# A change to a kernel

A Trainium2 kernel in Tile. Each change is traced through the code before it is run; then its result is given, and at the end why.

## The inputs

From the reference program:

~~~python
D_MODEL = 1024
BATCH = 1
SEQ = 512
DEPTH = 1
DEC_BATCH = 8
DEC_SEQ = 4
PAST_LEN = 4096
PAGE_SIZE = 128
A_WIDTH = D_MODEL // 2
A_HEAD_K = 128
A_HEADS = A_WIDTH // A_HEAD_K
A_HEAD_V = A_WIDTH // A_HEADS
A_CHUNK = 64
B_WIDTH = D_MODEL // 2
B_HEAD = 64
B_HEADS = B_WIDTH // B_HEAD
DECAY_LORA = 64
AAA_LORA = 64
GATE_LORA = 128
D_FF = 4 * D_MODEL
NORM_EPS = 1e-6
HGRN_NORM_EPS = 1e-5
GN_EPS = 64e-5
DECAY_SCALE = 0.6065306597126334
A_COLS = 4 * A_WIDTH
B_COLS = 3 * B_WIDTH + DECAY_LORA + AAA_LORA + GATE_LORA
GATE_COLS = 2 * D_MODEL
IN_COLS = A_COLS + B_COLS + GATE_COLS
kernel_name = "hgrn2_rwkv7_gated_hybrid_step"
_first_inputs = setup_inputs
_narrow_inputs = setup_inputs
~~~

The reference program's inputs, by name, type and shape:

~~~text
x_prompt: float32 [1, 512, 1024]
x_sample: float32 [8, 4, 1024]
state_hgrn: float32 [1, 8, 4, 128, 128]
state_wkv: float32 [1, 8, 8, 64, 64]
state_shift: float32 [1, 8, 1024]
norm_mix_g: float32 [1, 1024]
w_in: float32 [1, 1024, 5888]
mu_shift: float32 [1, 1792]
w_decay0: float32 [1, 512]
w_decay_up: float32 [1, 64, 512]
a0: float32 [1, 512]
w_aaa_up: float32 [1, 64, 512]
w_gate_up: float32 [1, 128, 512]
k_k: float32 [1, 512]
k_a: float32 [1, 512]
r_k: float32 [1, 8, 64]
ln_x_w: float32 [1, 512]
ln_x_b: float32 [1, 512]
lb_logits: float32 [2, 512]
hgrn_norm_w: float32 [1, 512]
w_a_out: float32 [1, 512, 1024]
w_b_out: float32 [1, 512, 1024]
w_out: float32 [1, 1024, 1024]
norm_mlp_g: float32 [1, 1024]
w_up: float32 [1, 1024, 4096]
w_down: float32 [1, 4096, 1024]
norm_final_g: float32 [1024]
~~~

## The kernel

This version passes the check below. Parts that the changes do not touch are left out, as marked.

~~~python
from contextlib import ExitStack
import concourse.bass as bass
import concourse.tile as tile
from concourse import mybir
from concourse._compat import with_exitstack
from concourse.masks import make_identity
F32 = mybir.dt.float32
F32R = mybir.dt.float32r
BF16 = mybir.dt.bfloat16
I32 = mybir.dt.int32
AF = mybir.ActivationFunctionType
ALU = mybir.AluOpType
AX = mybir.AxisListType
D = 1024
SEQ = 512
NB = 8
NT = 4
NSMP = NB * NT
TOK = SEQ + NSMP
COLS = TOK + NB
HALF = TOK // 2
BHALF = COLS // 2
BCUT = 256
A0 = 0
B0 = 2048
G0 = 3840
DSC = 0.6065306597126334
NORM_EPS = 1e-6
HGRN_EPS = 1e-5
GN_EPS = 64e-5
NS_X = 28
NS_Y = 12
NS_O = 12
NS_M = 43
NST = 4
NKEEP = 2
TORD = (1, 0, 3, 2, 4)
STARTUP = "s0 t01 n01 s1 t11 s2 t00 t10 n00 s3 t41 t21 t40 w n10 n11 t20 s4 n21 t30 n20 t31 n30 n40 n41 n31"
WPOS = 1
SQV = (1, 0, 0, 1, 1)
LOP = (1, 1, 1, 1, 1, 0, 1, 1, 1, 0)
PQ, LQ, ZQ, TQ = 0, 0, 1, 0
POOL_LO = 1
PULL = 5
NPB = 9
NPX, NPY = 8, 9
ORDER = """l0 l1 k1 c1 v1 +lo k0 c0 r0 v0 c2 r3 r1 +rw0 v3 q0 =25 f0 i0 i3 g0 +hg0 f1 i1 g1 k3 q1 +hg1 v2 G8 k2 G10
r2 +rw1 +rs =34 i2 g3 q2 G2 G1 f2 f3 =52 q3 G3 =93 G7 g2 +hs +hg3x G13 G4 G11 G15 G9 G12 G5 G6 G14 =56 +hg2 G0"""
def bc(ap, axis, n):
    sh = list(ap.shape)
    sh.insert(axis, n)
    return ap.unsqueeze(axis).to_broadcast(sh)
@with_exitstack
def hybrid_step(ctx: ExitStack, tc: tile.TileContext, i, o):
    nc = tc.nc
    V, A, P, T = nc.vector, nc.scalar, nc.gpsimd, nc.tensor
    DQ = nc.scalar
    QS = nc.sync, nc.scalar, nc.gpsimd
    uid = [0]
    def nm(s):
        uid[0] += 1
        return f"{s}{uid[0]}"
    const = ctx.enter_context(tc.tile_pool(name="const", bufs=1))
    small = ctx.enter_context(tc.tile_pool(name="small", bufs=2))
    pipe = ctx.enter_context(tc.tile_pool(name="pipe", bufs=3))
    dram = ctx.enter_context(tc.tile_pool(name="dram", bufs=1, space=bass.MemoryType.DRAM))
    psd = ctx.enter_context(tc.tile_pool(name="psd", bufs=3, space=bass.MemoryType.PSUM))
    pystack, pxstack = ExitStack(), ExitStack()
    psy = pystack.enter_context(tc.tile_pool(name="psy", bufs=2, space=bass.MemoryType.PSUM))
    pse = pxstack.enter_context(tc.tile_pool(name="pse", bufs=1, space=bass.MemoryType.PSUM))
    psr = pxstack.enter_context(tc.tile_pool(name="psr", bufs=1, space=bass.MemoryType.PSUM))
    op = ctx.enter_context(tc.tile_pool(name="op", bufs=NS_O))
    yp_ = ctx.enter_context(tc.tile_pool(name="yp", bufs=NS_Y))
    hstack = ExitStack()
    hp = hstack.enter_context(tc.tile_pool(name="hp", bufs=1))
    krp = hstack.enter_context(tc.tile_pool(name="krp", bufs=2))
    xp_ = hstack.enter_context(tc.tile_pool(name="xp", bufs=NS_X))
    def S(n, dt=F32, name="s"):
        return xp_.tile([128, 552], dt, tag="x", name=nm(name))[:, 0:n]
    def Y(n, dt=F32, name="y"):
        return yp_.tile([128, 552], dt, tag="y", name=nm(name))[:, 0:n]
    def O(n, dt=F32, name="o"):
        return op.tile([128, 552], dt, tag="o", name=nm(name))[:, 0:n]
    def ph(name="ph"):
        return psd.tile([128, 512], F32, tag="d", name=nm(name))
    def pe(name="pe"):
        return pse.tile([128, 2, 512], F32, tag="e", name=nm(name))
    def pr(name="pr"):
        return psr.tile([128, 512], F32, tag="r", name=nm(name))
    def py(name="py"):
        return psy.tile([128, 512], F32, tag="y", name=nm(name))
    class Lane:
        def __init__(self, S, two, one):
            self.S, self.two, self.one, self.work = S, two, one, []
    turn = [0]
    def one_x(name):
        turn[0] ^= 1
        return pe(name)[:, 0] if turn[0] else pr(name)
    def two_x(name):
        t = pe(name)
        return [t[:, 0], t[:, 1]]
    LX = Lane(S, two_x, one_x)
    LY = Lane(Y, lambda name: [py(name), py(name)], py)
    def mm(out, lhsT, rhs, start=True, stop=True):
        T.matmul(out, lhsT, rhs, start=start, stop=stop)
    def act(out, in_, func=AF.Copy, **kw):
        A.activation(out=out, in_=in_, func=func, **kw)
    def tt(out, a, b, op, eng=None):
        (eng or V).tensor_tensor(out=out, in0=a, in1=b, op=op)
    def stt(out, a, s, b, op0, op1):
        V.scalar_tensor_tensor(out=out, in0=a, scalar=s, in1=b, op0=op0, op1=op1)
    def tsc(out, a, s1, op0, s2=None, op1=ALU.bypass, eng=None):
        (eng or V).tensor_scalar(out=out, in0=a, scalar1=s1, scalar2=s2, op0=op0, op1=op1)
    def rsq(x, scale=None, eps=None):
        n, m = x.shape
        y, t = (small.tile([128, 16], F32, tag=f"rs{e}", name=nm("rs"))[0:n, 0:m] for e in range(2))
        if scale is not None:
            tsc(x, x, scale, ALU.mult, eps, ALU.add)
        tsc(y.bitcast(I32), x.bitcast(I32), 1, ALU.arith_shift_right)
        tsc(y.bitcast(I32), y.bitcast(I32), -1.0, ALU.mult, 1597463007.0, ALU.add)
        for it in range(3):
            tt(t, y, y, ALU.mult)
            stt(t, t, -0.5, x, ALU.mult, ALU.mult)
            stt(x if it == 2 else y, t, 1.5, y, ALU.add, ALU.mult)
    ident = const.tile([128, 128], F32, name="ident")
    make_identity(nc, ident)
    eps_n = const.tile([128, 1], F32, name="eps_n")
# ... lines 128 to 130 left out
    def split(st):
        w = W()
        w.hi = pipe.tile([128, 1024], F32R, tag="whi", name=nm("whi"))
        w.lo = pipe.tile([128, 1024], F32R, tag="wlo", name=nm("wlo"), bufs=2)
        act(w.hi, st)
        tt(w.lo, st, w.hi.bitcast(F32), ALU.subtract)
        return w
    def load8(src, c):
        st = pipe.tile([128, 1024], F32, tag="stage", name=nm("st"), bufs=NST)
        nc.sync.dma_start(out=st.rearrange("p (k c) -> p k c", k=8),
                          in_=src[:, c:c + 128].rearrange("(k p) c -> p k c", p=128))
        return st
    warm = small.tile([128, 1], F32, tag="warm", name="warm", bufs=1)
    act(warm, eps_n, AF.Sqrt)
    xin = {}
    gm_r = Y(128, name="gm_r")[0:8]
    gmix = const.tile([128, 8], F32, name="gmix")
# ... lines 148 to 165 left out
    h_hi = hp.tile([128, 8, COLS], F32R, name="h_hi")
    h_lo = hp.tile([128, 8, COLS], F32R, name="h_lo")
    xt_d = dram.tile([128, 8, TOK], F32, name="xt_d")
    ssx = small.tile([128, 16], F32, tag="ssx", name="ssx", bufs=1)
# ... lines 170 to 182 left out
        act(s_, s_, AF.Sqrt, scale=1.0 / D, bias=eps_n[0:n])
# ... lines 184 to 188 left out
    def transposed(t, e):
        n = 128 if t < 4 else NSMP + NB
        m = 128 if t < 4 else NSMP
        px = ph("pv_px").rearrange("p (k c) -> p k c", c=128)
        for k in range(4):
            T.transpose(px[:, k, 0:n], xin[t][e][0:n, 128 * k:128 * k + 128], ident[0:n, 0:n])
        xTs[t, e] = xT = Y(512, name="xT").rearrange("p (k c) -> p k c", k=4)
        act(xT[:, :, 0:n], px[:, :, 0:n])
        QS[TQ].dma_start(out=xt_d[:, 4 * e:4 * e + 4, 128 * t:128 * t + m], in_=xT[:, :, 0:m])
# ... lines 198 to 219 left out
        def __getattr__(self, name):
            def call(*a, **kw):
                return tc.keep_in_program_order(getattr(P, name)(*a, **kw))
            return call
    late = Late()
    ones = const.tile([128, 128], F32, name="ones")
    I2 = const.tile([128, 64], F32, name="I2")
    msk = const.tile([128, 2, 64], F32, name="msk")
    lmk = const.tile([128, 6, 32], F32, name="lmk")
    smk = const.tile([128, 64], F32, name="smk")
    bmk = const.tile([128, NB], F32, name="bmk")
    hm = const.tile([128, 2], F32, name="hm")
    mneg = const.tile([128, 1], F32, name="mneg")
# ... lines 233 to 280 left out
    rst64 = const.tile([128, SEQ], BF16, name="rst64")
    V.memset(rst64, 1.0)
    V.memset(rst64.rearrange("p (n w) -> p n w", w=64)[:, :, 0:1], 0.0)
    rst128 = const.tile([128, SEQ], BF16, name="rst128")
    V.memset(rst128, 1.0)
    V.memset(rst128.rearrange("p (n w) -> p n w", w=128)[:, :, 0:1], 0.0)
    rst4 = const.tile([128, 128], BF16, name="rst4")
# ... lines 288 to 293 left out
    prm = const.tile([128, nrow], F32, name="prm")
    pofs = {}
    r0 = 0
    for name, n in rows:
        src = i[name]
        if name == "r_k":
            flat = src.rearrange("l (a h) k -> (l a) (h k)", a=4)
        else:
            flat = src.rearrange("l (a k) -> (l a) k", k=128)
        QS[PQ].dma_start(out=prm_r[r0:r0 + n, :], in_=flat)
        pofs[name] = r0
        r0 += n
    pp = pr("pv_pp")
    T.transpose(pp[:, 0:nrow], prm_r, ident[0:nrow, 0:nrow])
# ... lines 308 to 311 left out
    def pv(name, j):
        return prm[:, pofs[name] + j:pofs[name] + j + 1]
    def load4(src, c):
        st = pipe.tile([128, 1024], F32, tag="stage", name=nm("st"), bufs=NST)
        nc.sync.dma_start(out=st.rearrange("p (k c) -> p k c", k=4),
                          in_=src[:, c:c + 256].rearrange("(k p) c -> p k c", p=128))
        return st
    def gemm(ps, w_hi, w_lo, x_hi, x_lo, n, first=True, last=True, late=0):
        K = len(w_hi)
        seq = [(w_hi, x_hi), (w_lo, x_hi), (w_hi, x_lo)]
        order = [(s, k) for s in range(3) for k in range(K - late)]
        order += [(s, k) for k in range(K - late, K) for s in range(3)]
        for s, k in order:
            w, x = seq[s]
            for j in range(2):
                mm(ps[:, j, 0:n], w[k], x[k][:, j * n:(j + 1) * n],
                   start=(first and s == 0 and k == 0), stop=(last and s == 2 and k == K - 1))
    def gemm_h(w_hi, w_lo, x_hi, x_lo, cuts, name):
        K = len(w_hi)
        res = []
        for a, b in zip(cuts, cuts[1:]):
            ps = ph(name)[:, 0:b - a]
            for s, (w, x) in enumerate([(w_hi, x_hi), (w_lo, x_hi), (w_hi, x_lo)]):
                for k in range(K):
                    mm(ps, w[k], x[k][:, a:b], s == 0 and k == 0, s == 2 and k == K - 1)
            res.append(ps)
        return res
    def in_unit(c, cuts=(0, HALF, TOK), w=None):
        w = w or split(load8(i["w_in"][0], c))
        wh = [w.hi[:, 128 * k:128 * k + 128] for k in range(8)]
        wl = [w.lo[:, 128 * k:128 * k + 128] for k in range(8)]
        return gemm_h(wh, wl, [h_hi[:, k] for k in range(8)], [h_lo[:, k] for k in range(8)], cuts, "in_unit_ps")
    def b_unit(jt):
        c = BCUT if jt >= 12 else BHALF
        ps = in_unit(B0 + 128 * jt, (0, c, COLS), pre if jt == 12 else None)
        U = O(552, name="U")
        act(U[:, 0:c], ps[0])
        act(U[:, c:COLS], ps[1])
        d = O(TOK, name="d")
        us, ds = (t_[:, SEQ:TOK].rearrange("p (b t) -> p b t", b=NB) for t_ in (U, d))
        tt(d[:, 1:SEQ], U[:, 0:SEQ - 1], U[:, 1:SEQ], ALU.subtract)
        P.tensor_scalar(out=d[:, 0:1], in0=U[:, 0:1], scalar1=-1.0, scalar2=0.0, op0=ALU.mult, op1=ALU.add)
        tt(ds[:, :, 1:NT], us[:, :, 0:NT - 1], us[:, :, 1:NT], ALU.subtract, P)
        tt(ds[:, :, 0], U[:, TOK:COLS], us[:, :, 0], ALU.subtract, P)
        xm = O(TOK, name="xm")
        stt(xm, d, pv("mu_shift", jt), U[:, 0:TOK], ALU.mult, ALU.add)
        return xm
    lw = S(512, name="lw")
    QS[LQ].dma_start(out=lw, in_=i["w_gate_up"][0])
    gwh, gwl = S(512, F32R, "lwh"), S(512, F32R, "lwl")
    act(gwh, lw)
    tt(gwl, lw, gwh.bitcast(F32), ALU.subtract)
    dwa = []
    for kind in range(2):
# ... lines 366 to 369 left out
        act(w, lw)
        r = slice(64 - 64 * kind, 128 - 64 * kind)
        tt(w[r], lw[r], w[r].bitcast(F32), ALU.subtract)
        dwa.append(w)
    def lora(kind, p):
        ps = pe("lora_ps")[:, :, 0:HALF]
        c = slice(128 * p, 128 * p + 128)
        if kind == 2:
            seq = [(gwh, gd_h), (gwl, gd_h), (gwh, gd_l)]
        else:
            r = slice(64 * kind, 64 * kind + 64)
            seq = [(dwa[kind], wa_h[kind]), (dwa[kind][r], wa_l[r])]
        for s_, (w, x) in enumerate(seq):
            for j in range(2):
                mm(ps[:, j], w[:, c], x[:, j * HALF:(j + 1) * HALF], s_ == 0, s_ == len(seq) - 1)
        return ps
    wa_l, gd_h, gd_l = (S(TOK, F32R, "lx") for _ in range(3))
    wa_h = [S(TOK, F32R, "lx") for _ in range(2)]
    def lora_in(kind):
        x = b_unit(12 + kind)
        if kind:
            act(x, x, AF.Tanh, scale=0.5)
            tsc(x, x, 0.5, ALU.mult, 0.5, ALU.add, eng=P)
            act(gd_h, x)
            tt(gd_l, x, gd_h.bitcast(F32), ALU.subtract)
            return
        act(x[0:64, :], x[0:64, :], AF.Tanh)
        xs = O(TOK, name="xs")
        for h in range(2):
            r, q = slice(64 * h, 64 * h + 64), slice(64 - 64 * h, 128 - 64 * h)
            act(wa_h[h][r], x[r])
            (nc.sync, DQ)[h].dma_start(out=xs[q], in_=x[r])
            act(wa_h[h][q], xs[q])
            tt(wa_l[r], x[r], wa_h[h][r].bitcast(F32), ALU.subtract)
    def h2(ap):
        return ap.rearrange("p (j n) -> p j n", j=2)
    KR, prep, fin = {}, set(), set()
    pcs = small.tile([128, 4, 8], F32, tag="pcs", name="pcs", bufs=1)
    bones = const.tile([128, 128], F32R, name="bones")
    bz = S(128, name="bz")
    P.memset(bz, 0.0)
    for h in range(2):
        P.memset(bz[64 * h:64 * h + 64, 64 * h:64 * h + 64], 1.0)
    act(bones, bz)
    zb_d = [dram.tile([4, 16, 32, 32], F32, name=f"zb_d{g}") for g in range(2)]
    xz_d = [dram.tile([4, 16, 32, 32], F32, name=f"xz_d{g}") for g in range(2)]
    gb_d = dram.tile([128, 4, TOK], F32, name="gb_d")
    bv, zb, Az, Ar, chan, VU, av, BE, yo = ({} for _ in range(9))
    zero = S(512, name="zero")
    P.memset(zero, 0.0)
    for g in range(2):
        QS[ZQ].dma_start(out=xz_d[g].rearrange("k b s t -> (k b s t)").rearrange("(p n) -> p n", p=128), in_=zero)
    gs = const.tile([128, 8, 4, NSMP], F32, name="gs")
    sa_d = dram.tile([128, 2, 2, TOK], F32, name="sa_d")
    def decay_and_a(p, sig, al):
        for e, (x, b) in enumerate(((sig, "w_decay0"), (al, "a0"))):
            act(h2(x), lora(e, p), AF.Tanh, scale=0.5, bias=pv(b, p))
            tsc(x, x, 0.5, ALU.mult, 0.5, ALU.add, eng=P)
    sig, al = {}, {}
    def first_pairs():
        for p in range(4):
            gB = S(TOK, name="gB")
            act(h2(gB), lora(2, p))
            DQ.dma_start(out=gb_d[:, p, :], in_=gB)
            yield
        for p in (0, 1):
            sig[p], al[p] = S(TOK, name="sig"), S(TOK, name="al")
            decay_and_a(p, sig[p], al[p])
            yield
    def later_pairs():
        for p in (2, 3):
            x = [S(TOK, name="sa") for _ in range(2)]
            decay_and_a(p, *x)
            for e in range(2):
                nc.sync.dma_start(out=sa_d[:, p - 2, e, :], in_=x[e])
            yield
    def halves(x):
        hi, lo = S(TOK, F32R, "sxh"), S(TOK, F32R, "sxl")
        act(hi, x)
        tt(lo, x, hi.bitcast(F32), ALU.subtract, P if POOL_LO else V)
        return hi, lo
    def head_sums(hi, lo):
        ps = pe("head_sums_ps")[:, :, 0:HALF]
        for k, y in enumerate((hi, lo)):
            for j in range(2):
                mm(ps[:, j], bones, y[:, j * HALF:(j + 1) * HALF], k == 0, k == 1)
        return ps
    def rw_batch(pairs, xk, xr, xv):
        nrm, sqp = {}, {}
        for p in pairs:
            sq = S(TOK, name="sq")
            act(sq, xk[p], AF.Square, scale=pv("k_k", p))
            sqp[p] = halves(sq)
        yield
        for p in pairs:
            nrm[p] = S(TOK, name="nrm")
            act(h2(nrm[p]), head_sums(*sqp[p]), AF.Sqrt)
        yield
        for p in pairs:
            if p >= 2:
                sig[p], al[p] = S(TOK, name="sig"), S(TOK, name="al")
                for e, x in enumerate((sig[p], al[p])):
                    nc.sync.dma_start(out=x, in_=sa_d[:, p - 2, e, :])
        for q, p in enumerate(pairs):
            tsc(nrm[p], nrm[p], 1e-12, ALU.max)
            V.reciprocal(out=nrm[p], in_=nrm[p])
            kkn = S(TOK, name="kkn")
            stt(kkn, xk[p], pv("k_k", p), nrm[p], ALU.mult, ALU.mult)
            b = S(SEQ, name="b")
            V.tensor_tensor_scan(b, rst64, sig[p][:, 0:SEQ], 0.0, ALU.mult, ALU.add)
            pw = S(520, name="pw").rearrange("p (n w) -> p n w", w=65)
            P.memset(pw[:, :, 0:1], 1.0)
            b8 = b.rearrange("p (n w) -> p n w", w=64)
            act(pw[:, :, 1:65], b8, AF.Exp, scale=-DSC)
            act(b, b, AF.Exp, scale=DSC)
            P.tensor_copy(out=pcs[:, p, :], in_=pw[:, :, 64])
            yield
            kka = S(TOK, name="kka")
            tt(kka, kkn, al[p], ALU.mult)
            tsc(al[p], al[p], -1.0, ALU.add, pv("k_a", p), ALU.mult)
            stt(al[p], al[p], 1.0, xk[p], ALU.add, ALU.mult)
            kp = al[p]
            eb = [S(512, name="eb").rearrange("p (n m w) -> p n m w", n=4, m=2) for _ in range(2)]
            for m, x in enumerate((kp, kka)):
                x8 = x[:, 0:SEQ].rearrange("p (n w) -> p n w", w=64)
                for e in range(2):
                    tt(eb[e][:, :, m], x8[:, 4 * e:4 * e + 4], b8[:, 4 * e:4 * e + 4], ALU.mult)
            yield
            KR[p] = krp.tile([128, 2, 8, 64], F32, tag="kr", name=nm("kr"))
            tt(KR[p][:, 0], kkn[:, 0:SEQ].rearrange("p (n w) -> p n w", w=64), pw[:, :, 0:64], ALU.mult)
            tt(KR[p][:, 1], xr[p][:, 0:SEQ].rearrange("p (n w) -> p n w", w=64), pw[:, :, 1:65], ALU.mult)
            rk = S(TOK, name="rk")
            stt(rk, xr[p], pv("r_k", p), kp, ALU.mult, ALU.mult)
            rk = halves(rk)
            yield
            bv[p] = S(TOK, name="bv")
            tt(h2(bv[p]), head_sums(*rk), h2(xv[p]), ALU.mult)
            for a, src in enumerate((sig[p], kkn, kka, kp, xr[p], xv[p], bv[p])):
                P.tensor_copy(out=gs[:, a, p, :], in_=src[:, SEQ:TOK])
            prep.add(p)
            yield
            for h in range(2):
                Az[p, h], Ar[p, h] = (S(512, name="A").rearrange("p (n w) -> p n w", w=64) for _ in range(2))
            for e in range(2):
                pa = pe("rw_batch_pa")
                for j in range(4):
                    for h in range(2):
                        r = slice(64 * h, 64 * h + 64)
                        mm(pa[:, h, 128 * j:128 * j + 128], eb[e][r, j], KR[p][r, :, 4 * e + j, :])
                p4 = pa.rearrange("p h (j m w) -> p h j m w", j=4, m=2)
                for m, dst in enumerate((Az, Ar)):
                    for h in range(2):
                        tt(dst[p, h][:, 4 * e:4 * e + 4, :], p4[:, h, :, m], bc(msk[:, m, :], 1, 4), ALU.mult)
                yield
            for k in range(4):
# ... lines 525 to 530 left out
            chan[p] = eb
    def swapped(src, dst):
        for n in range(8):
            for h in range(2):
                r = slice(64 * h, 64 * h + 64)
                (mm if h else T.transpose)(dst[r, 64 * n:64 * n + 64], src[r, 64 * n:64 * n + 64], ident[r, r])
    def rw_values(g):
        for j in range(4):
            VU[g, j] = S(512, name="VU").rearrange("p (n e h w) -> p n e h w", n=2, e=2, h=2)
            pt = LX.one("rw_batch_pt")
            for n in range(2):
                for e in range(2):
                    c0 = 64 * (2 * j + n)
                    T.transpose(pt[0:64, 256 * n + 128 * e:256 * n + 128 * e + 128], xv[2 * g + e][:, c0:c0 + 64], ident)
            act(VU[g, j][0:64].rearrange("p n e h w -> p (n e h w)"), pt[0:64])
            if j % 2:
                yield
# ... lines 548 to 566 left out
    def rw_inverse(g):
        bn = small.tile([128, 416], F32, tag="bn", name=nm("bn"), bufs=1)
        x = small.tile([128, 416], F32, tag="xi", name=nm("xi"), bufs=1)
# ... lines 570 to 585 left out
            def blk(t, o, h=h, n=n):
                return (t[:, o:o + 34 * h * n].rearrange("p (b r) -> p b r", r=34 * h)[:, :, 0:16 * h]
                        .rearrange("p b (i c) -> p b i c", c=16)[:, :, :, 0:h])
# ... lines 589 to 606 left out
        P.tensor_copy(out=xr_[64:128], in_=x[64:128, 0:256])
        P.tensor_copy(out=x[0:64, 256:384], in_=x[0:64, 0:128])
# ... lines 609 to 612 left out
        for a_, m_, o_, i0, i1, t0, t1, n in ([(l, bT_, y, 2 * q, 2 * q + 2, 0, 16, 16) for q in range(4)]
                                              + [(y, xT_, xo, 0, 8, 0, 8, 8)]
                                              + [(y, xT_, xo, 4 * q, 4 * q + 4, 8, 16, 16) for q in range(2)]):
# ... lines 616 to 621 left out
        D = Dg[g] = S(512, name="D16").rearrange("p (b t) -> p b t", b=16)
# ... lines 623 to 625 left out
    def rw_solve(p):
        D = Dg[p // 2][:, 8 * (p % 2):8 * (p % 2) + 8, :]
        XT = S(256, name="XT").rearrange("p (b t) -> p b t", b=8)
# ... lines 629 to 634 left out
        py = pr("rw_solve_py")[:, 0:256].rearrange("p (b t) -> p b t", b=8)
# ... lines 636 to 639 left out
        YT = S(256, name="YT").rearrange("p (b t) -> p b t", b=8)
# ... lines 641 to 651 left out
    def rw_chain(g):
# ... lines 653 to 655 left out
        ST = {p: S(512, name="st").rearrange("p (n w) -> p n w", w=64) for p in pairs}
# ... lines 657 to 707 left out
    def gn(y, ng, S):
        s1 = small.tile([128, 8], F32, tag="gs1", name=nm("gs1"))[:, 0:ng]
        V.tensor_reduce(out=s1, in_=y, axis=AX.X, op=ALU.add)
        tsc(s1, s1, -1.0 / 64, ALU.mult)
        tt(y, y, bc(s1, 2, 64), ALU.add)
        sq = S(64 * ng, name="gsq").rearrange("p (g w) -> p g w", g=ng)
        act(sq, y, AF.Square)
        s2 = small.tile([128, 8], F32, tag="gs2", name=nm("gs2"))[:, 0:ng]
        V.tensor_reduce(out=s2, in_=sq, axis=AX.X, op=ALU.add)
        rsq(s2, 1.0 / 64, GN_EPS)
        tt(y, y, bc(s2, 2, 64), ALU.mult)
    ob_d = dram.tile([128, 4, TOK], F32, name="ob_d")
# ... lines 720 to 726 left out
        P.tensor_copy(out=gs[:, 7, p, :], in_=gB[:, SEQ:TOK])
        og = S(SEQ, name="og")
        act(og, pt, AF.Identity, scale=pv("ln_x_w", p), bias=pv("ln_x_b", p))
# ... lines 730 to 735 left out
    def rw_state(L, p):
        ps = L.one("rw_state_ps").rearrange("p (q c) -> p q c", q=4)
        sn = L.S(512, name="sn").rearrange("p (q h k) -> p q h k", q=4, h=2)
        for b in range(2):
            for h in range(2):
                nc.sync.dma_start(out=sn[64 * b:64 * b + 64, :, h, :],
                                  in_=i["state_wkv"][0, b::2, 2 * p + h].rearrange("b v k -> v b k"))
        for q in range(4):
            T.transpose(ps[:, q, :], sn[:, q].rearrange("p h k -> p (h k)"), ident)
        s0T[p] = L.S(512, name="s0T").rearrange("p (b v) -> p b v", b=NB)
        act(s0T[p].rearrange("p b v -> p (b v)"), ps.rearrange("p q c -> p (q c)"))
        yield
# ... lines 748 to 750 left out
        t1, t2, t3, t4, t5 = (L.S(512, name="rs") for _ in range(5))
        bs, bm, pS, og_ = (t1[:, 128 * j:128 * j + 128] for j in range(4))
        kr, be = (t2[:, 256 * j:256 * j + 256].rearrange("p (q m c) -> p q m c", q=4, m=2) for j in range(2))
        ms, bt, uv, zs, u0, un0 = (t[:, 256 * j:256 * j + 256].rearrange("p (q c) -> p q c", q=4)
                                   for t in (t3, t4, t5) for j in range(2))
        V.tensor_tensor_scan(bs, rst4, sig.rearrange("p q c -> p (q c)"), 0.0, ALU.mult, ALU.add)
        tt(bm, bs, sig.rearrange("p q c -> p (q c)"), ALU.subtract)
        act(pS, bs, AF.Exp, scale=-DSC)
        act(bm, bm, AF.Exp, scale=-DSC)
        act(bs, bs, AF.Exp, scale=DSC)
# ... lines 761 to 774 left out
        ps = L.one("rw_sample_ps")[:, 0:256].rearrange("p (q c) -> p q c", q=4)
# ... lines 776 to 780 left out
        for src, dst in ((bd, bt), (vx, uv)):
# ... lines 782 to 858 left out
        def meanwhile():
            yield from rw_values(g)
            for p in pairs:
                yield from rw_tokens(p)
            if g == 0:
                yield from later_pairs()
        more = meanwhile()
        for _ in rw_inverse(g):
# ... lines 867 to 875 left out
    gt_d = dram.tile([16, 128, TOK], F32, name="gt_d")
    def gate_unit(j):
        ps = in_unit(G0 + 128 * j)
        g = O(TOK, name="gt")
        for j_ in range(2):
            act(g[:, j_ * HALF:(j_ + 1) * HALF], ps[j_], AF.Tanh, scale=0.5)
        nc.sync.dma_start(out=gt_d[j], in_=g)
    lbt = small.tile([128, 4, 4], F32, tag="lbt", name="lbt", bufs=1)
# ... lines 884 to 895 left out
    ga = const.tile([128, 5, 4, NSMP], F32, name="ga")
    ss_h = const.tile([128, 4, 4], F32, name="ss_h")
    xq, xk2, xb, xvv, xg = {}, {}, {}, {}, {}
    oa_d = dram.tile([128, 4, TOK], F32, name="oa_d")
    def a_unit(kind, h):
        ps = in_unit(A0 + 512 * kind + 128 * h)
# ... lines 902 to 925 left out
    def decayed(dst, q, k, b, E, h):
        v = lambda a: a.rearrange("p (n e w) -> p n e w", e=2, w=h)
        n = b.shape[1] // (2 * h)
        m = v(b)[:, :, 0, h - 1:h].to_broadcast([128, n, h])
        tt(v(E)[:, :, 0], m, v(b)[:, :, 0], ALU.subtract)
        tt(v(E)[:, :, 1], v(b)[:, :, 1], m, ALU.subtract)
        act(E, E, AF.Exp)
        tt(v(dst)[:, :, 0], v(k)[:, :, 0], v(E)[:, :, 0], ALU.mult)
        tt(v(dst)[:, :, 1], v(q)[:, :, 1], v(E)[:, :, 1], ALU.mult)
    def hg_head(L, h):
# ... lines 936 to 942 left out
        at = L.S(512, name="att").rearrange("p (c t) -> p c t", c=4)
        P.memset(at, 0.0)
        for l, hw in enumerate((16, 8, 4, 2, 1, 0)):
            if hw:
                E = L.S(SEQ, name="E")
                X = L.S(SEQ, name="X")
# ... lines 949 to 969 left out
        for hw, po_ in ((32, p32), (64, p64)):
            E = L.S(SEQ, name="E")
            X = L.S(SEQ, name="X")
# ... lines 973 to 987 left out
        el = small.tile([128, 4], F32, tag="el", name=nm("el"))
        P.tensor_copy(out=el, in_=c4(qh)[:, :, 127])
# ... lines 990 to 994 left out
        for src, dst in ((v, vt), (kh, kt)):
# ... lines 996 to 1003 left out
        st = L.S(512, name="hst").rearrange("p (c t) -> p c t", c=4)
# ... lines 1005 to 1016 left out
        act(y, po, AF.Copy, scale=0.5)
# ... lines 1018 to 1030 left out
    def hg_sample(L):
        q, lf, k, v, g = (ga[:, a].rearrange("p h t -> p (h t)") for a in range(5))
        t1, t2, t3 = (L.S(512, name="hs") for _ in range(3))
        b, E, X, qh = (t1[:, 128 * j:128 * j + 128] for j in range(4))
        kh, tv, y, jk = (t2[:, 128 * j:128 * j + 128] for j in range(4))
        og, at, el = t3[:, 0:128], t3[:, 128:160], t3[:, 160:192]
# ... lines 1037 to 1055 left out
        P.tensor_copy(out=el, in_=qh.rearrange("p (n t) -> p n t", t=NT)[:, :, NT - 1])
# ... lines 1057 to 1059 left out
        for src, dst, lo in ((kh, tk, 1), (v, vs, 2)):
# ... lines 1061 to 1084 left out
        for e in range(2):
# ... lines 1086 to 1094 left out
            for h in range(4):
# ... lines 1096 to 1103 left out
                if h % 2:
                    yield
        act(y, po, AF.Copy, scale=0.5)
        po2 = L.one("hg_sample_po2")[:, 0:128]
        for h in range(4):
            r = slice(32 * h, 32 * h + 32)
            mm(po2[r, :], at[r, :], tv[r, :])
        stt(y, po2, 0.5, y, ALU.mult, ALU.add)
        ss = small.tile([128, 1], F32, tag="sss", name="sss", bufs=1)
        act(jk, y, AF.Square, accum_out=ss)
        rsq(ss, 1.0 / 128, HGRN_EPS)
        tsc(y, y, ss, ALU.mult)
# ... lines 1116 to 1118 left out
        for h in range(4):
            r = slice(32 * h, 32 * h + 32)
            stt(og[:, r], pt[:, r], pv("hgrn_norm_w", h), g[:, r], ALU.mult, ALU.mult)
        DQ.dma_start(out=oa_d[:, :, SEQ:TOK], in_=og.rearrange("p (h t) -> p h t", h=4))
        yield
    def pump1(L):
        while L.work:
            try:
                next(L.work[0])
                return True
            except StopIteration:
                L.work.pop(0)
        return False
    def pump(nx, ny):
        for k in range(max(nx, ny)):
            if k < nx:
                pump1(LX)
            if k < ny:
                pump1(LY)
    def states(L):
        while len(prep) < 4:
            yield
        for p in range(4):
            yield from rw_state(L, p)
        yield from rw_sample(L)
    rate = NPX, NPY
    for tok in ORDER.split():
# ... lines 1146 to 1149 left out
        if c == "+":
            L = LX if n[-1] == "x" or n[:2] == "rw" else LY
            if n[:2] == "rs":
                L.work.append(states(L))
            elif n[:2] == "hs":
                L.work.append(hg_sample(L))
            elif n[:2] == "lo":
                LX.work.append(first_pairs())
            elif n[:2] == "rw":
                L.work.append(rw_all(int(n[2:])))
            else:
                L.work.append(hg_head(L, int(n[2])))
            continue
        n = int(n)
# ... lines 1164 to 1179 left out
    mp = ctx.enter_context(tc.tile_pool(name="mp", bufs=NS_M))
    def M(n, dt=F32, name="t"):
        return mp.tile([128, 552], dt, tag="m", name=nm(name))[:, 0:n]
    def shift_rows():
        x9 = pipe.tile([128, D], F32, tag="stage", name="x9", bufs=NST)
        g9 = pipe.tile([128, D], F32, tag="stage", name="g9", bufs=NST)
# ... lines 1186 to 1188 left out
        jk = pipe.tile([128, D], F32R, tag="whi", name="jk9")
        s9 = small.tile([128, 1], F32, tag="s9", name="s9", bufs=1)
        act(jk[0:9], x9[0:9], AF.Square, accum_out=s9[0:9])
        rsq(s9[0:9], 1.0 / D, NORM_EPS)
        stt(x9[0:9], x9[0:9], s9[0:9], g9[0:9], ALU.mult, ALU.mult)
        DQ.dma_start(out=o["sh_p"][0, 0:1, :], in_=x9[0:1])
        DQ.dma_start(out=o["sh_s"][0], in_=x9[1:9])
    mb, m_hi, m_lo = {}, [], []
    def half_unit(w, x_hi, x_lo, jj):
        return gemm_h([w.hi[:, 256 * k + 128 * jj:256 * k + 128 * jj + 128] for k in range(4)],
                      [w.lo[:, 256 * k + 128 * jj:256 * k + 128 * jj + 128] for k in range(4)],
                      x_hi, x_lo, (0, HALF, TOK), "half_unit_ps")
    def branch(src):
        hi, lo = [], []
        for k in range(4):
            x = O(TOK, name="ox")
            nc.sync.dma_start(out=x, in_=src[:, k, :])
            hi.append(M(TOK, F32R, "oh"))
            lo.append(M(TOK, F32R, "ol"))
            act(hi[k], x)
            tt(lo[k], x, hi[k].bitcast(F32), ALU.subtract)
        return hi, lo
    ob = branch(ob_d)
    for jp in range(4):
        w = split(load4(i["w_b_out"][0], 256 * jp))
        for jj in range(2):
            j = 2 * jp + jj
            gt = O(TOK, name="gtb")
            nc.sync.dma_start(out=gt, in_=gt_d[8 + j])
            ps = half_unit(w, *ob, jj)
            mb[j] = M(TOK, name="mb")
            for e in range(2):
                r = slice(e * HALF, (e + 1) * HALF)
                stt(mb[j][:, r], gt[:, r], 1.0, ps[e], ALU.add, ALU.mult)
            pump(0, NPB)
    while pump1(LY):
        pass
    pystack.close()
    psm = ctx.enter_context(tc.tile_pool(name="psm", bufs=2, space=bass.MemoryType.PSUM))
    pst = ctx.enter_context(tc.tile_pool(name="pst", bufs=1, space=bass.MemoryType.PSUM))
    def pd(name="pd"):
        return psm.tile([128, 2, 512], F32, tag="m", name=nm(name))
    oa = branch(oa_d)
    for jp in range(4):
        w = split(load4(i["w_a_out"][0], 256 * jp))
        for jj in range(2):
            j = 2 * jp + jj
            gt = O(TOK, name="gta")
            nc.sync.dma_start(out=gt, in_=gt_d[j])
            ps = half_unit(w, *oa, jj)
            for e in range(2):
                r = slice(e * HALF, (e + 1) * HALF)
                stt(gt[:, r], gt[:, r], 1.0, ps[e], ALU.add, ALU.mult)
            tt(gt, gt, mb[j], ALU.add)
            m_hi.append(M(TOK, F32R, "mh"))
            m_lo.append(M(TOK, F32R, "ml"))
            act(m_hi[j], gt, AF.Copy, scale=0.5)
            stt(m_lo[j], gt, 0.5, m_hi[j].bitcast(F32), ALU.mult, ALU.subtract)
    shift_rows()
    def full_unit(src, c, x_hi, x_lo, ps=None, first=True, last=True, r0=0, late=0):
        st = load8(src[r0:r0 + 1024], c)
        w = split(st)
        ps = ps if ps is not None else pd()
        gemm(ps, [w.hi[:, 128 * k:128 * k + 128] for k in range(8)], [w.lo[:, 128 * k:128 * k + 128] for k in range(8)],
             x_hi, x_lo, HALF, first, last, late)
        return ps
    x2, xg_hi, xg_lo = [], [], []
    ssq = M(TOK, name="ssq")
    for j in range(8):
        xr2 = M(TOK, name="x2")
        nc.sync.dma_start(out=xr2, in_=xt_d[:, j, :])
        ps = full_unit(i["w_out"][0], 128 * j, m_hi, m_lo, late=2 * (j == 0))[:, :, 0:HALF]
        tt(h2(xr2), h2(xr2), ps, ALU.add)
        x2.append(xr2)
        xg_hi.append(M(TOK, F32R, "xgh"))
        xg_lo.append(M(TOK, F32R, "xgl"))
        act(xg_hi[j], xr2, AF.Copy, scale=pv("norm_mlp_g", j))
        stt(xg_lo[j], xr2, pv("norm_mlp_g", j), xg_hi[j].bitcast(F32), ALU.mult, ALU.subtract)
        if j == 0:
            act(ssq, xr2, AF.Square)
        else:
            sq = M(TOK, name="sq2")
            act(sq, xr2, AF.Square)
            tt(ssq, ssq, sq, ALU.add)
    rsb = M(TOK, name="rsb")
    def row_scale():
        st = small.tile([128, 5], F32, tag="st", name="st", bufs=1)
        V.memset(st, 1.0)
        pss = ph("full_unit_pss")
        for t in range(5):
            n = 128 if t < 4 else NSMP
            mm(pss[0:n, t:t + 1], ssq[:, 128 * t:128 * t + n], ones[:, 0:1])
        tsc(st[:, 0:4], pss[:, 0:4], 1.0 / D, ALU.mult, NORM_EPS, ALU.add)
        tsc(st[0:NSMP, 4:5], pss[0:NSMP, 4:5], 1.0 / D, ALU.mult, NORM_EPS, ALU.add)
        rsq(st)
        for t in range(5):
            n = 128 if t < 4 else NSMP
            if t in (0, 4):
                pb = ph("full_unit_pss")
            T.transpose(pb[:, 128 * (t % 4):128 * (t % 4) + n], st[0:n, t:t + 1].to_broadcast([n, 128]), ident[0:n, 0:n])
            if t >= 3:
                act(rsb[:, 512 * (t - 3):512 + 32 * (t - 3)], pb[:, 0:512 - 480 * (t - 3)])
    gF = []
    ssf = small.tile([128, 8], F32, tag="ssf", name="ssf", bufs=1)
    ssp = small.tile([128, 4, 8], F32, tag="ssp", name="ssp", bufs=1)
    sss = small.tile([128, 4], F32, tag="sss2", name="sss2", bufs=1)
    yt, ys, pss_ = {}, [], []
    def finish(e, j):
        if not gF:
            for k in range(2):
                gF.append(Y(512, name="gF"))
                nc.sync.dma_start(out=gF[k], in_=i["norm_final_g"].unsqueeze(0)[:, 512 * k:512 * k + 512]
                                  .to_broadcast([128, 512]))
        if e and j % 4 == 0:
            pss_.append(ph("fin_s"))
        pt = pst.tile([128, 512], F32, tag="t", name=nm("fin_t"))[:, 0:256]
        for t in range(2):
            c = 256 * e + 128 * t
            T.transpose(pt[:, 128 * t:128 * t + 128], x2[j][:, c:c + 128], ident)
        if e:
            T.transpose(pss_[-1][0:NSMP, 128 * (j % 4):128 * (j % 4) + 128], x2[j][:, SEQ:TOK], ident)
        g = gF[j // 4]
        if j % 2 == 0:
            yt[e, j // 2] = Y(512, name="yt").rearrange("p (t c) -> p t c", t=2)
        jk = M(256, name="jk")
        for t in range(2):
            act(jk[:, 128 * t:128 * t + 128], pt[:, 128 * t:128 * t + 128], AF.Square,
                accum_out=ssp[:, 2 * e + t, j:j + 1])
        tt(yt[e, j // 2][:, :, 128 * (j % 2):128 * (j % 2) + 128], pt.rearrange("p (t c) -> p t c", t=2),
           bc(g[:, 128 * (j % 4):128 * (j % 4) + 128], 1, 2), ALU.mult)
        if e and j % 4 == 0:
            ys.append(M(512, name="ys"))
        if e and j % 2:
            k, c = j // 4, slice(128 * (j % 4) - 128, 128 * (j % 4) + 128)
            jk = M(256, name="jk")
            act(jk[0:NSMP], pss_[k][0:NSMP, c], AF.Square, accum_out=sss[0:NSMP, j // 2:j // 2 + 1])
            tt(ys[k][0:NSMP, c], pss_[k][0:NSMP, c], g[0:NSMP, c], ALU.mult)
    def final(e):
        f = ssf[:, 4 + 2 * e:6 + 2 * e]
        V.tensor_reduce(out=f, in_=ssp[:, 2 * e:2 * e + 2], axis=AX.X, op=ALU.add)
        act(f, f, AF.Sqrt, scale=1.0 / D, bias=eps_n)
        V.reciprocal(out=f, in_=f)
        if e:
            f1 = ssf[0:NSMP, 0:1]
            V.tensor_reduce(out=f1, in_=sss[0:NSMP], axis=AX.X, op=ALU.add)
            act(f1, f1, AF.Sqrt, scale=1.0 / D, bias=eps_n[0:NSMP])
            V.reciprocal(out=f1, in_=f1)
        def scaled(k, t, eng):
            y = yt[e, k][:, t]
            if eng is A:
                act(y, y, AF.Copy, scale=f[:, t:t + 1])
            else:
                tsc(y, y, f[:, t:t + 1], ALU.mult)
        def put(k, q):
            q.dma_start(out=o["y_p"][0, 256 * e:256 * e + 256, 256 * k:256 * k + 256]
                        .rearrange("(t p) c -> p t c", p=128), in_=yt[e, k])
        for t in range(2):
            scaled(0, t, V)
            scaled(1, t, A)
        put(0, nc.sync)
        for t in range(2):
            scaled(2, t, V)
            scaled(3, t, (A, V)[t])
        put(2, nc.sync)
        put(3, nc.sync)
        if e:
            for k in range(2):
                if k:
                    act(ys[k][0:NSMP], ys[k][0:NSMP], AF.Copy, scale=f1)
                else:
                    tsc(ys[k][0:NSMP], ys[k][0:NSMP], f1, ALU.mult, 1.0, ALU.mult, eng=P)
                (nc.sync, nc.scalar)[k].dma_start(out=o["y_s"].rearrange("b t d -> (b t) d")[:, 512 * k:512 * k + 512],
                                                  in_=ys[k][0:NSMP])
        put(1, nc.scalar)
    for e in range(2):
        hd_hi, hd_lo = [], []
        for f in range(16):
            ps = full_unit(i["w_up"][0], 2048 * e + 128 * f, xg_hi, xg_lo,
                           late=2 * (e == 0 and f == 0))[:, :, 0:HALF]
            if e == 0 and f == 0:
                row_scale()
            r = Y(TOK, name="r")
            for b in range(2):
                stt(r[:, HALF * b:HALF * b + HALF], ps[:, b], 0.0, rsb[:, HALF * b:HALF * b + HALF], ALU.max, ALU.mult)
            act(r, r, AF.Square)
            for c, hd in enumerate((hd_hi, hd_lo)):
                slot = M if f < 9 else O if 2 * f + c < 18 + NS_O else Y
                hd.append(slot(TOK, F32R, "hd"))
            act(hd_hi[f], r)
            tt(hd_lo[f], r, hd_hi[f].bitcast(F32), ALU.subtract)
        for j in range(8):
            ps = pd("full_unit_ps")
            for kb in range(2 - e):
                full_unit(i["w_down"][0], 128 * j, hd_hi[8 * kb:8 * kb + 8], hd_lo[8 * kb:8 * kb + 8], ps,
                          kb == 0, kb == 1 - e, 2048 * e + 1024 * kb)
            for b in range(2):
                r = slice(HALF * b, HALF * b + HALF)
                tt(x2[j][:, r], x2[j][:, r], ps[:, b, 0:HALF], ALU.add)
    wd = []
    for j in range(8):
        st = load8(i["w_down"][0, 3072:4096], 128 * j)
        if j < 8 - NKEEP:
            w = []
            for k in range(2):
                hi, lo = M(512, F32R, "wkh"), M(512, F32R, "wkl")
                c = slice(512 * k, 512 * k + 512)
                act(hi, st[:, c])
                tt(lo, st[:, c], hi.bitcast(F32), ALU.subtract)
                w.append((hi, lo))
            wd.append([[w[k // 4][q][:, 128 * (k % 4):128 * (k % 4) + 128] for k in range(8)] for q in range(2)])
        else:
            w = split(st)
            wd.append([[v[:, 128 * k:128 * k + 128] for k in range(8)] for v in (w.hi, w.lo)])
    for e in range(2):
        r = slice(256 * e, 256 + 288 * e)
        for j in range(8):
            ps = ph("full_unit_ps")[:, 0:256 + 32 * e]
            hi, lo = wd[j]
            for s, (w, x) in enumerate(((hi, hd_hi), (lo, hd_hi), (hi, hd_lo))):
                for k in range(8):
                    mm(ps, w[k], x[8 + k][:, r], s == 0 and k == 0, s == 2 and k == 7)
            if e or j:
                finish(*((e, j - 1) if j else (0, 7)))
            if e and not j:
                final(0)
            tt(x2[j][:, r], x2[j][:, r], ps, ALU.add)
    finish(1, 7)
    final(1)
_INS = ['x_prompt', 'x_sample', 'state_hgrn', 'state_wkv', 'state_shift', 'norm_mix_g', 'w_in', 'mu_shift',
        'w_decay0', 'w_decay_up', 'a0', 'w_aaa_up', 'w_gate_up', 'k_k', 'k_a', 'r_k', 'ln_x_w', 'ln_x_b',
        'lb_logits', 'hgrn_norm_w', 'w_a_out', 'w_b_out', 'w_out', 'norm_mlp_g', 'w_up', 'w_down', 'norm_final_g']
_OUTS = [('y_p', (1, 512, 1024)), ('y_s', (8, 4, 1024)), ('hg_p', (1, 1, 4, 128, 128)), ('wkv_p', (1, 1, 8, 64, 64)),
         ('sh_p', (1, 1, 1024)), ('hg_s', (1, 8, 4, 128, 128)), ('wkv_s', (1, 8, 8, 64, 64)), ('sh_s', (1, 8, 1024))]
def kernel(**inputs):
    import numpy as _np
    import concourse.bacc as _bacc
    import concourse.tile as _tile
    from concourse import mybir as _mybir
    from concourse.bass_utils import run_bass_kernel_spmd as _run
    nc = _bacc.Bacc("TRN2", target_bir_lowering=False, num_devices=1)
    arrays, ins, outs = {}, {}, {}
    for name in _INS:
        a = _np.ascontiguousarray(inputs[name])
        arrays[f"in_{name}_dram"] = a
        ins[name] = nc.dram_tensor(f"in_{name}_dram", a.shape, _mybir.dt.from_np(a.dtype), kind="ExternalInput").ap()
    for j, (name, shape) in enumerate(_OUTS):
        outs[name] = nc.dram_tensor(f"out_{j}_dram", shape, _mybir.dt.float32, kind="ExternalOutput").ap()
# ... lines 1436 to 1440 left out
~~~

## The check

Each version is built for the chip and then run in the instruction-level simulator with its race detector on. The run must end, and the outputs must be finite and agree with the reference within bounds. A version can fail by a data race, a semaphore race, a deadlock, NaN or inf, wrong values, a read of memory that it has not written, or a refusal by the build. The simulator fills memory that was never written with NaN and refuses most reads of bytes that still belong to an earlier tile. Tile gives a tile its slot at its first write; tiles of one tag take their slots in the order in which the code first writes them, while other ready work may be reordered; a deadlock over slots is found when the kernel is built.

## Change 1, to the kernel above

~~~diff
--- before.py
+++ after.py
@@ -31,7 +31,8 @@
 NS_X = 28
 NS_Y = 12
 NS_O = 12
-NS_M = 43
+NS_M = 44
+NS_L = 2
 NST = 4
 NKEEP = 2
 TORD = (1, 0, 3, 2, 4)
@@ -419,7 +420,7 @@
     P.memset(zero, 0.0)
     for g in range(2):
         QS[ZQ].dma_start(out=xz_d[g].rearrange("k b s t -> (k b s t)").rearrange("(p n) -> p n", p=128), in_=zero)
-    gs = const.tile([128, 8, 4, NSMP], F32, name="gs")
+    gs = hp.tile([128, 8, 4, NSMP], F32, name="gs")
     sa_d = dram.tile([128, 2, 2, TOK], F32, name="sa_d")
     def decay_and_a(p, sig, al):
         for e, (x, b) in enumerate(((sig, "w_decay0"), (al, "a0"))):
@@ -1225,6 +1226,7 @@
         pass
     pystack.close()
     psm = ctx.enter_context(tc.tile_pool(name="psm", bufs=2, space=bass.MemoryType.PSUM))
+    sp = ctx.enter_context(tc.tile_pool(name="sp", bufs=1))
     pst = ctx.enter_context(tc.tile_pool(name="pst", bufs=1, space=bass.MemoryType.PSUM))
     def pd(name="pd"):
         return psm.tile([128, 2, 512], F32, tag="m", name=nm(name))
@@ -1360,30 +1362,143 @@
                 (nc.sync, nc.scalar)[k].dma_start(out=o["y_s"].rearrange("b t d -> (b t) d")[:, 512 * k:512 * k + 512],
                                                   in_=ys[k][0:NSMP])
         put(1, nc.scalar)
-    for e in range(2):
-        hd_hi, hd_lo = [], []
-        for f in range(16):
-            ps = full_unit(i["w_up"][0], 2048 * e + 128 * f, xg_hi, xg_lo,
-                           late=2 * (e == 0 and f == 0))[:, :, 0:HALF]
-            if e == 0 and f == 0:
-                row_scale()
-            r = Y(TOK, name="r")
-            for b in range(2):
-                stt(r[:, HALF * b:HALF * b + HALF], ps[:, b], 0.0, rsb[:, HALF * b:HALF * b + HALF], ALU.max, ALU.mult)
-            act(r, r, AF.Square)
-            for c, hd in enumerate((hd_hi, hd_lo)):
-                slot = M if f < 9 else O if 2 * f + c < 18 + NS_O else Y
-                hd.append(slot(TOK, F32R, "hd"))
-            act(hd_hi[f], r)
-            tt(hd_lo[f], r, hd_hi[f].bitcast(F32), ALU.subtract)
-        for j in range(8):
-            ps = pd("full_unit_ps")
-            for kb in range(2 - e):
-                full_unit(i["w_down"][0], 128 * j, hd_hi[8 * kb:8 * kb + 8], hd_lo[8 * kb:8 * kb + 8], ps,
-                          kb == 0, kb == 1 - e, 2048 * e + 1024 * kb)
-            for b in range(2):
-                r = slice(HALF * b, HALF * b + HALF)
-                tt(x2[j][:, r], x2[j][:, r], ps[:, b, 0:HALF], ALU.add)
+    lh, rh = slice(0, HALF), slice(HALF, TOK)
+    slots = {}
+    def hd(c):
+        n = slots[c] = slots.get(c, -1) + 1
+        if c == 3:
+            return (M if n < 2 else O if n < 2 + NS_O else Y)(TOK, F32R, "hd")
+        return (O if n < NS_O else M if n < NS_O + 10 else Y)(TOK, F32R, "hd")
+    def parts(c, v):
+        hi, lo = hd(c), hd(c)
+        act(hi, v)
+        tt(lo, v, hi.bitcast(F32), ALU.subtract)
+        return hi, lo
+    def up_unit(c, f):
+        ps = full_unit(i["w_up"][0], 1024 * c + 128 * f, xg_hi, xg_lo,
+                       late=2 * (c == 0 and f == 0))[:, :, 0:HALF]
+        if c == 0 and f == 0:
+            row_scale()
+        r = Y(TOK, name="r")
+        for b in range(2):
+            stt(r[:, HALF * b:HALF * b + HALF], ps[:, b], 0.0, rsb[:, HALF * b:HALF * b + HALF], ALU.max, ALU.mult)
+        return r
+    def even(r):
+        bt, t23 = Y(TOK, name="bt"), Y(TOK, name="t23")
+        act(bt[:, lh], r[:, lh], AF.Square)
+        act(t23[:, rh], r[:, rh], AF.Square)
+        tt(bt[:, rh], t23[:, rh], bt[:, lh], ALU.subtract)
+        return bt, t23
+    def odd(c, k, r, bt, t23, p0, H):
+        b2 = Y(TOK, name="b2")
+        act(b2, r, AF.Square)
+        tt(t23[:, rh], b2[:, rh], t23[:, rh], ALU.subtract)
+        tt(t23[:, lh], b2[:, rh], bt[:, rh], ALU.subtract)
+        p2 = parts(c, b2)
+        t4 = Y(HALF, name="t4")
+        tt(t4, t23[:, lh], b2[:, lh], ALU.subtract)
+        p3 = parts(c, t23)
+        if k % 2 == 0:
+            H[:] = [hd(c), hd(c)]
+        q = (lh, rh)[k % 2]
+        act(H[0][:, q], t4)
+        tt(H[1][:, q], t4, H[0][:, q].bitcast(F32), ALU.subtract)
+        cut = lambda p, h: [v[:, h] for v in p]
+        return {1: cut(p0, lh), 5: cut(p0, rh), 2: cut(p2, lh), 3: cut(p2, rh), 6: cut(p3, lh), 7: cut(p3, rh),
+                4: cut(H, q)}
+    acc = [[M(TOK, name="acc") for _ in range(2)] for _ in range(4)]
+    def down_weights(c, jp):
+        src = i["w_down"][0][1024 * c:1024 * c + 1024].rearrange("(k h p) c -> p h k c", h=2, p=128)
+        t = []
+        for h in (1, 0):
+            st = pipe.tile([128, 1024], F32, tag="stage", name=nm("st"), bufs=NST)
+            for r in range(2):
+                nc.sync.dma_start(out=st[:, 512 * r:512 * r + 512].rearrange("p (k c) -> p k c", k=4),
+                                  in_=src[:, h, :, 256 * jp + 128 * r:256 * jp + 128 * r + 128])
+            t.append(st)
+        t2, t1 = t
+        w2 = W()
+        w2.hi = pipe.tile([128, 1024], F32R, tag="whi", name=nm("whi"))
+        w2.lo = sp.tile([128, 1024], F32R, tag="slo", name=nm("slo"), bufs=NS_L)
+        act(w2.hi, t2)
+        act(w2.lo, w2.hi.bitcast(F32), AF.Copy, scale=-1.0)
+        P.dma_start(out=w2.lo, in_=t2, accum_op=ALU.add)
+        sx = sp.tile([128, 1024], F32, tag="sx", name=nm("sx"))
+        u, v = slice(0, 512), slice(512, 1024)
+        tt(sx[:, v], t1[:, u], t1[:, v], ALU.subtract)
+        tt(t1[:, v], t1[:, v], t2[:, v], ALU.add)
+        w1 = split(t1)
+        tt(sx[:, u], t1[:, v], t1[:, u], ALU.subtract)
+        w3 = split(sx)
+        s4 = t1[:, u]
+        tt(s4, t2[:, u], sx[:, u], ALU.subtract)
+        w4 = W()
+        w4.hi = pipe.tile([128, 1024], F32R, tag="whi", name=nm("whi"))[:, u]
+        w4.lo = pipe.tile([128, 1024], F32R, tag="wlo", name=nm("wlo"), bufs=2)[:, u]
+        act(w4.hi, s4)
+        tt(w4.lo, s4, w4.hi.bitcast(F32), ALU.subtract)
+        cut = lambda w, a: [[x[:, a + 128 * k:a + 128 * k + 128] for k in range(4)] for x in (w.hi, w.lo)]
+        return {1: cut(w1, 0), 5: cut(w1, 512), 6: cut(w3, 0), 7: cut(w3, 512), 2: cut(w2, 0), 4: cut(w2, 512),
+                3: cut(w4, 0)}
+    def down(c, ops, jp):
+        w = down_weights(c, jp)
+        def product(m, ps, first):
+            seq = {0: ((0, 0), (0, 1), (1, 0)), 1: ((1, 0), (0, 0), (0, 1))}[first]
+            n = 0
+            order = [(s, k) for s in seq for k in range(3)] + [(s, 3) for s in seq] if jp == 0 else \
+                [(s, k) for s in seq for k in range(4)]
+            for (a, b), k in order:
+                mm(ps, w[m][a][k], ops[k][m][b], n == 0, n == 11)
+                n += 1
+        for q, (m0, m1) in enumerate(((1, 5), (6, 7))):
+            ps = pd("full_unit_ps")[:, :, 0:HALF]
+            product(m0, ps[:, 0], 0)
+            product(m1, ps[:, 1], 0)
+            if c:
+                tt(h2(acc[jp][q]), h2(acc[jp][q]), ps, ALU.add)
+            else:
+                act(h2(acc[jp][q]), ps)
+        xa, xb = x2[2 * jp], x2[2 * jp + 1]
+        p4, ps = ph("full_unit_ps")[:, 0:HALF], pd("full_unit_ps")[:, :, 0:HALF]
+        product(2, ps[:, 0], 0)
+        product(4, p4, 1)
+        tt(xb[:, lh], xb[:, lh], p4, ALU.subtract)
+        product(3, ps[:, 1], 0)
+        tt(h2(xa), h2(xa), ps, ALU.add)
+    def combine(jp):
+        xa, xb = x2[2 * jp], x2[2 * jp + 1]
+        a, b = acc[jp]
+        tt(xa, xa, a, ALU.add)
+        tt(b[:, lh], b[:, lh], a[:, lh], ALU.add)
+        tt(b[:, rh], b[:, rh], b[:, lh], ALU.add)
+        tt(xa[:, rh], xa[:, rh], b[:, lh], ALU.add)
+        tt(h2(xb), h2(xb), bc(b[:, rh], 1, 2), ALU.add)
+        tt(xb[:, rh], xb[:, rh], a[:, rh], ALU.add)
+    hd_hi, hd_lo = [], []
+    def plain(r):
+        act(r, r, AF.Square)
+        hi, lo = parts(3, r)
+        hd_hi.append(hi)
+        hd_lo.append(lo)
+    r0 = None
+    for c in range(3):
+        ops, H = [], []
+        for f in range(8):
+            if f % 2 == 0:
+                bt, t23 = r0 if f == 0 and c else even(up_unit(c, f))
+                p0 = parts(c, bt)
+            else:
+                ops.append(odd(c, f // 2, up_unit(c, f), bt, t23, p0, H))
+        r0 = up_unit(c + 1, 0)
+        if c < 2:
+            r0 = even(r0)
+        for jp in range(4):
+            down(c, ops, jp)
+    plain(r0)
+    for f in range(1, 8):
+        plain(up_unit(3, f))
+        if f < 5:
+            combine(f - 1)
     wd = []
     for j in range(8):
         st = load8(i["w_down"][0, 3072:4096], 128 * j)
@@ -1406,7 +1521,7 @@
             hi, lo = wd[j]
             for s, (w, x) in enumerate(((hi, hd_hi), (lo, hd_hi), (hi, hd_lo))):
                 for k in range(8):
-                    mm(ps, w[k], x[8 + k][:, r], s == 0 and k == 0, s == 2 and k == 7)
+                    mm(ps, w[k], x[k][:, r], s == 0 and k == 0, s == 2 and k == 7)
             if e or j:
                 finish(*((e, j - 1) if j else (0, 7)))
             if e and not j:
~~~

### Trace

1. The diff, in order.
 - `NS_M` 43→44, new `NS_L = 2`. This affects tag "m" in pool mp and the new tag "slo".
 - `gs` moves from const to hp, with the same shape.
 - New pool `sp`, with tags "slo" (2) and "sx" (1), each [128,1024] F32/F32R.
 - The e/f/j loop is replaced by three chunks of a seven-product block scheme. It brings new `hd`, `parts`, `up_unit`, `even`, `odd`, `acc`, `down_weights`, `down`, `combine` and `plain`. Tags touched are o, m, y, stage, whi, wlo, slo, sx; PSUM tags m and d.
 - The final matmul index changes from `x[8 + k]` to `x[k]`.

2. Space.
 - Old hstack: h_hi and h_lo 2·8·552·4 = 35328, kr 2·4096 = 8192, xp 28·2208 = 61824, total 105344.
 - New hstack: with gs (8·4·32·4 = 4096) it is 109440, while const falls by 4096, so the head of the kernel is unchanged.
 - Tail: mp 44·2208 = 97152 plus sp 3·4096 = 12288 gives 109440, exactly the new hstack. The peak does not rise.
 - PSUM: psd 3 + psm 4 + pst 1 = 8 banks, as before.

3. Can gs be read after hp is released? Its printed writers are the `P.tensor_copy(out=gs[...])` lines in rw_batch and the rw_out fragment. Its expected reader, rw_sample, is left out, as are the lines around the close of hstack. `branch(ob_d)` loads all TOK columns of ob_d, sample columns included, so the sample part must be traced before the first mp tile. Nothing printed puts a gs read later.

4. Algebra, weight side.
 - The view "(k h p) c -> p h k c" takes row 256k+128h+p, so h is the parity of f. `for h in (1, 0)` followed by `t2, t1 = t` gives t2 = [A12|A22], t1 = [A11|A21], with the column halves being j = 2jp and 2jp+1.
 - `sx[:, v]` = A11−A21 = S3, then `t1[:, v]` = A21+A22 = S1, so w1 = [A11|S1]. `sx[:, u]` = S1−A11 = S2, so w3 = [S2|S3]. `s4` = A12−S2 = S4.
 - The S3 line reads A21 before the S1 line overwrites it. split(t1) and S2 read A11 before s4 overwrites it. Tile orders these overwrites.

5. Algebra, activation side.
 - bt = [B11 | B12−B11], so T1 is the right half. b2 = [B21|B22].
 - `t23[:, rh]` = B22−B12 = T3, `t23[:, lh]` = B22−T1 = T2, t4 = T2−B21 = T4.
 - The dictionary pairs 1:A11·B11, 5:S1·T1, 2:A12·B21, 3:S4·B22, 6:S2·T2, 7:S3·T3, 4:A22·T4, which agrees with the weight keys.
 - H: k=0 makes the pair and writes lh; k=1 writes rh; k=2 makes a new pair. Each `cut(H,q)` takes only the half just written, so nothing unwritten is read.

6. Combination.
 - acc[0] = [P1|P5], acc[1] = [P6|P7]; c=0 writes them with act and later chunks add. xa gets [P2|P3]; xb's left half loses P4.
 - combine: xa += [P1|P5]; b.lh = P6+P1; b.rh = P7+P6+P1; xa.rh += P1+P6; xb += U3 in both halves; xb.rh += P5.
 - Results: P1+P2, P1+P6+P5+P3, U3−P4, U3+P5. All four blocks are right.
 - `if f < 5: combine(f - 1)` runs jp 0..3 once each, after down of c=2 and before the final adds to x2.

7. Matmul flags. `product` issues 3·4 = 12 matmuls. For jp=0 that is 9 with k<3, then 3 with k=3; n==0 starts and n==11 stops either way. `first=1` permutes the three terms only. The Trainium skill says a starting matmul clears bits over its 2 KiB bank. ps[:,0] and ps[:,1] are separate banks and p4 has its own, so product 4 running between 2 and 3 disturbs neither.

8. M slots. Live: x2 8, xg 16, rsb 1, acc 8 = 33. Per chunk hd takes 4·6 + 2·2 = 28 tiles: 12 O, 10 M (indices 12–21), 6 Y. M peaks at 43 of 44; ssq is dead after row_scale. For c=3: 2 M, 12 O, 2 Y. Then wd takes 24, after combine and the last up_unit have freed acc and xg: 8+2+24 = 34, leaving 10 for ys and jk.

9. Y slots, 12. At k=3 of a chunk: bt, t23, r, b2, t4 and six hd tiles = 11. The lookahead holds 6 + r + bt + t23 = 9. When the next chunk's f=1 starts, 6+2+r+b2+t4 = 11 even with none of the six hd tiles freed. The tail: hd 2, gF 2, yt 8 = 12. It fits.

10. Does whi, with three slots, hang on four tiles? w2.hi, w1.hi and w3.hi fill it, and w4.hi is written before any product in the code. Its slot comes from w1.hi, whose last readers are products 1 and 5. Those are TensorE work needing w1, ops and a psm slot, and nothing from w4. wlo with two slots has the same shape: w4.lo takes w1.lo's. The psm slot for (1,5) frees on readers from the previous jp. Even if ACT and VectorE stand at w4, TensorE advances, so there is no cycle.

11. Next jp: w2.hi waits on products 6 and 7, w1.hi on product 3 or on 2 and 4, all of the previous jp. stage: t1 and t2 use two of four. sx, one slot, is released by split(sx) and s4; w3 resolves before w4. slo has two. No cycle.

12. The new DMA: `P.dma_start(out=w2.lo, in_=t2, accum_op=ALU.add)` after `act(w2.lo, ..., scale=-1.0)`. It gives t2−hi, the low part. The skill ties accumulate and cast to the GpSimd queue, and says a float32r destination always casts; this is issued on gpsimd. It also warns that nothing holds an accumulate's destination: the earlier writer is ACT and the later readers are matmuls, both Tile dependencies on one tile, with no second DMA on those bytes. t2 is afterwards only read. Whether accumulate and the cast to float32r may combine is something the skill does not say; some risk of refusal stays.

13. Other operands. `tt(xb[:, lh], xb[:, lh], p4, ...)` and `tt(h2(acc), h2(acc), ps)` have one PSUM input each. `bc(b[:, rh], 1, 2)` is [128,2,272], matching h2(xb). w_up columns reach 1024·3+128·7+128 = 4096, in range. hd_hi has eight entries, so `x[k]` is right with w_down rows 3072:4096.

14. Weighing. Values, slots and space all close; the space total is exactly the old one. The riskiest access is the accumulating DMA into w2.lo, closed by its gpsimd queue and by Tile's ordering after `act(w2.lo, ...)`. The second is w4's slot in whi, closed by products 1 and 5 not needing w4. A pass is the forecast, with a build refusal of that DMA as the main alternative.

Verdict before the run: it passes the check (chance of passing: 82 in 100).

### Result

The version passed the check. It also gave the right result on a Trainium2 chip.

## Why change 1 passed

A near version deadlocked:

~~~text
DeadlockException: Deadlock detected!
Tile hd1296_9275 (needed by I-9277, InstActivation from kernel.py::108) is waiting for a slot of tag 'm' of pool 'mp' (bufs=41); all of that tag's slots are held by acc1077_7764, acc1078_7765, acc1079_7766, acc1080_7767, acc1081_7768, acc1082_7769, acc1083_7770, acc1084_7771, hd1274_9130, hd1275_9131, hd1283_9199, hd1284_9200, hd1291_9265, hd1292_9266, hd1294_9271, hd1295_9272, rsb1076_7760, x21013_7242, x21020_7305, x21028_7370, x21036_7435, x21044_7500, x21052_7565, x21060_7630, x21068_7695, xgh1018_7300, xgh1025_7363, xgh1033_7428, xgh1041_7493, xgh1049_7558, xgh1057_7623, xgh1065_7688, xgh [cut]
[cut]
~~~

From that version to this one:

~~~diff
--- before.py
+++ after.py
@@ -32,6 +32,6 @@
 NS_Y = 12
 NS_O = 12
-NS_M = 41
-NS_L = 1
+NS_M = 44
+NS_L = 2
 NST = 4
 NKEEP = 2
~~~

The version could most easily have broken at the slot count of tag "m". The message and code give the rule: tiles holding every slot must not wait on work that itself needs another slot.

In the second chunk, eight `x2`, sixteen `xg_hi`/`xg_lo`, `rsb` and eight `acc` tiles are live: 33. `hd` then gives a chunk 28 tiles: 12 from `O`, 10 from `M`, 6 from `Y`. The peak is 43, so `NS_M = 44` leaves one spare.

With `NS_M = 41` only eight of the ten fit. The visible holders are eight `acc`, eight `hd`, `rsb`, eight `x2` and `xgh` names before the cut. With the `xgl` tiles, likely in the cut part, that makes 41. By the order of names, `hd1296` is likely `H[0]` of the third pair, first written by `act(H[0][:, q], t4)`. Its holders are needed later: `xg` by further `up_unit` calls, `hd` by `down`, `acc` by `combine`. Nothing can release.

The first chunk's `hd` tiles escape because `acc` is first written in its `down`: 25 + 10 = 35. The message does not involve `NS_L`; whether `NS_M` alone cures the near version was not run.

The trace in hindsight. The forecast was right. Step 8 decided it: 33 long-lived tiles plus ten `hd` give "M peaks at 43 of 44", and the near version's deadlock at the ninth of those `hd` tiles fits that count. Step 14 named the accumulating DMA as the riskiest access, while the near version broke on the slots of step 8. Step 3 rested on left-out lines for the reads of `gs`, and step 12 left open whether accumulate and a float32r destination may combine. The result settles both for this version: it built, passed the check, and gave the right result on the chip.

To carry over. When a change adds tiles that live across loop trips to a shared tag, count the long-lived tiles plus one trip's tiles in a trip after the first, when all of them have been written, and compare with `bufs`.
